# A change to a kernel

A Trainium2 kernel in raw Bass. Each change is traced through the code before it is run; then its result is given, and at the end why.

## The inputs

From the reference program:

~~~python
D_MODEL = 1024
BATCH = 1
SEQ = 1024
DEPTH = 1
CHUNK = 64
HEAD_DIM = 64
HEAD_UNIT = D_MODEL // (4 * HEAD_DIM)
SB_HEADS = HEAD_UNIT
DIFF_HEADS = HEAD_UNIT
CA_HEADS = HEAD_UNIT
SB_WIDTH = SB_HEADS * HEAD_DIM
DIFF_WIDTH = DIFF_HEADS * 2 * HEAD_DIM
CA_WIDTH = CA_HEADS * HEAD_DIM
MIX_WIDTH = SB_WIDTH + DIFF_WIDTH + CA_WIDTH
QKV_WIDTH = 3 * MIX_WIDTH
Q_BLOCK = 128
CA_LEFT_CHUNKS = 8
CA_BAND = (CA_LEFT_CHUNKS + 1) * CHUNK
CA_REL_CLIP = 128
T5_BUCKETS = 32
T5_MAX_DIST = 256
N_GROUPS = 4
EXPERTS_PER_GROUP = 8
N_EXPERTS = N_GROUPS * EXPERTS_PER_GROUP
TOP_K_INNER = 2
D_EXPERT = 512
MOE_BLOCK = 128
EPS = 1e-6
kernel_name = "hybrid_sb_diff_chunk_hmoe"
_drawn_inputs = setup_inputs
def setup_inputs(seed: int = 0) -> dict:
    key = jax.random.key(seed)
    ks = jax.random.split(key, 20)
    f32 = jnp.float32
    def nrm(k, shape, scale):
        return jax.random.normal(k, shape, f32) * scale
    return {
        'x': nrm(ks[0], (BATCH, SEQ, D_MODEL), 1.0),
        't5_bias': nrm(ks[1], (T5_BUCKETS, DIFF_HEADS), 0.1),
        'attn_norm': 1.0 + nrm(ks[2], (DEPTH, D_MODEL), 0.02),
        'w_in': nrm(ks[3], (DEPTH, D_MODEL, QKV_WIDTH), D_MODEL ** -0.5),
        'diff_qk_norm': 1.0 + nrm(ks[4], (DEPTH, 2, HEAD_DIM), 0.02),
        'diff_lambda': nrm(ks[5], (DEPTH, 4, HEAD_DIM), 0.1),
        'diff_subln': 1.0 + nrm(ks[6], (DEPTH, 2 * HEAD_DIM), 0.02),
        'ca_qk_norm': 1.0 + nrm(ks[7], (DEPTH, 2, HEAD_DIM), 0.02),
        'ca_rel_bias': nrm(ks[8], (DEPTH, 2 * CA_REL_CLIP + 1, CA_HEADS), 0.1),
        'w_out': nrm(ks[9], (DEPTH, MIX_WIDTH, D_MODEL), MIX_WIDTH ** -0.5),
        'ffn_norm': 1.0 + nrm(ks[10], (DEPTH, D_MODEL), 0.02),
        'router_group_w': nrm(ks[11], (DEPTH, D_MODEL, N_GROUPS), D_MODEL ** -0.5),
        'router_group_b': nrm(ks[12], (DEPTH, N_GROUPS), 0.01),
        'router_expert_w': nrm(ks[13], (DEPTH, D_MODEL, N_EXPERTS), D_MODEL ** -0.5),
        'router_expert_b': nrm(ks[14], (DEPTH, N_EXPERTS), 0.01),
        'expert_w_gate': nrm(ks[15], (DEPTH, N_EXPERTS, D_MODEL, D_EXPERT), D_MODEL ** -0.5),
        'expert_w_up': nrm(ks[16], (DEPTH, N_EXPERTS, D_MODEL, D_EXPERT), D_MODEL ** -0.5),
        'expert_w_down': nrm(ks[17], (DEPTH, N_EXPERTS, D_EXPERT, D_MODEL), D_EXPERT ** -0.5),
    }
def setup_inputs(seed=0):
    import zlib
    import numpy as np
    out = dict(_drawn_inputs(seed))
    spreads = {}
    factors = {'ca_qk_norm': 8.0,
     'ca_rel_bias': 20.58,
     'router_group_b': 12.213,
     'router_expert_b': 15.423,
     'diff_subln': 3.133,
     'ffn_norm': 3.533}
    for name, (base, spread) in spreads.items():
        noise = np.random.default_rng([zlib.crc32(name.encode()), seed]).standard_normal(out[name].shape)
        drawn = base * np.exp(spread * noise) if base else spread * noise
        out[name] = __import__('jax').numpy.asarray(drawn.astype(out[name].dtype))
    for name, factor in factors.items():
        out[name] = (out[name] * factor).astype(out[name].dtype)
    return out
~~~

## The kernel

This version passes the check below. Parts that the changes do not touch are left out, as marked.

~~~python
import math
from contextlib import ExitStack
import numpy as np
import concourse.bass as bass
from concourse import mybir
ALU = mybir.AluOpType
ACT = mybir.ActivationFunctionType
AX = mybir.AxisListType
F32 = mybir.dt.float32
F32R = mybir.dt.float32r
BF16 = mybir.dt.bfloat16
I32 = mybir.dt.int32
U32 = mybir.dt.uint32
P = 128
BANK = 512
# ... lines 16 to 19 left out
HEAD = 64
# ... lines 21 to 23 left out
BAND = 4
TOP = 2
# ... lines 26 to 43 left out
def hybrid_block(nc, x, t5_bias, attn_norm, w_in, diff_qk_norm, diff_lambda, diff_subln, ca_qk_norm,
                 ca_rel_bias, w_out, ffn_norm, group_w, group_b, expert_w, expert_b, w_gate, w_up, w_down, out):
    _, S, D = x.shape
    QKV = w_in.shape[2]
    NE, _, DE = w_gate.shape[1:]
    NG = group_w.shape[2]
    EG = NE // NG
    T = S // P
    KD = D // P
    KE = DE // P
    CH = QKV // BANK
    NR = NG + NE
    NB = NE + TOP * S // P
    SBW = D // 4
# ... lines 58 to 61 left out
    SB_PAIRS, DF_PAIRS, CA_PAIRS = SBW // P, 2 * SBW // P, SBW // P
# ... lines 63 to 70 left out
    y_rows = nc.dram_tensor("y_rows", [TOP * S, D], F32).ap()
    with ExitStack() as ctx:
        def sb(name, shape, dt=F32):
            return ctx.enter_context(nc.sbuf_tensor(name, shape, dt))
        def sem(name):
            return ctx.enter_context(nc.semaphore(name))
        ARENA = 49152
        arena = sb("arena", [P, ARENA])
# ... lines 79 to 84 stand in the diff
            if dt != F32:
                v = v.bitcast(dt)
            if len(dims) == 1:
                return v
            names = "abcd"[:len(dims)]
            sizes = {c: d for c, d in zip(names[1:], dims[1:])}
            return v.rearrange(f"p ({' '.join(names)}) -> p {' '.join(names)}", **sizes)
        proj = part(0, T, QKV)
        x_all = part(16384, T, D)
        aT_hi = rounded("aT_hi", 24576, KD, S)
        merged = part(24576, T, D)
# ... lines 96 to 103 left out
        lam_in = part(4 * QKV + 3 * BANK + CA_LINE + 1, 4 * HEAD)
        lam_junk = part(4 * QKV + 3 * BANK + CA_LINE + 1 + 4 * HEAD, HEAD)
        lines_in = part(5 * QKV - 304, T5_BUCKETS + 2 * CLIP + 1)[0:NH]
        q_stage, k_stage = part(32768, T, P), part(33792, T, P)
        squares = part(32768, 2, T, P)
        qT_hi, qT_lo = rounded("qT_hi", 34816, S), rounded("qT_lo", 35840, S)
        kT_hi, kT_lo = rounded("kT_hi", 36864, S), rounded("kT_lo", 37888, S)
        df_bias = part(38912, S)
# ... lines 112 to 142 stand in the diff
        subln = sb("subln", [P, 2 * HEAD])
        qk_gain = sb("qk_gain", [P, 4])
        lam_sum = sb("lam_sum", [P, 2])
# ... lines 146 to 192 left out
        blk_end = sb("blk_end", [P, NE])
        blk_start = sb("blk_start", [P, NE])
        rank = sb("rank", [P, TOP, T])
        rank_i = sb("rank_i", [P, TOP, T], I32)
        hi_i = sb("hi_i", [P, TOP, T], I32)
        lo_i = sb("lo_i", [P, TOP, T], I32)
        hi_f = sb("hi_f", [P, TOP, T])
        lo_f = sb("lo_f", [P, TOP, T])
        first_blk = sb("first_blk", [P, TOP, T])
        blk = sb("blk", [P, TOP, T])
        empty = sb("empty", [P, NB])
# ... lines 204 to 210 stand in the diff
        def banks(first, n):
            return psum[:, first:first + n, :].rearrange("p a b -> p (a b)")
        s_const = sem("s_const")
        s_ident = sem("s_ident")
        s_waits_met = sem("s_waits_met")
        s_pool_const = sem("s_pool_const")
        s_lines_in = sem("s_lines_in")
        s_lines = sem("s_lines")
        s_lines_out = sem("s_lines_out")
        s_dve_const = sem("s_dve_const")
        s_lam_sum = sem("s_lam_sum")
        s_lam_exp = sem("s_lam_exp")
        s_lam = sem("s_lam")
        s_x = [sem(f"s_x{i}") for i in range(4)]
        n_sq = sem("n_sq"); n_ms = sem("n_ms"); n_rstd = sem("n_rstd"); n_a = sem("n_a")
        n_tp = sem("n_tp"); n_aT_act = sem("n_aT_act"); n_aT_dve = sem("n_aT_dve")
        n_aT_lo = n_aT_dve
        w_landed = [sem(f"w_landed{i}") for i in range(2)]
        w_hi = sem("w_hi"); w_lo = sem("w_lo"); w_half_used = sem("w_half_used")
        acc_ready = sem("acc_ready"); acc_act = sem("acc_act"); acc_dve = sem("acc_dve")
        def attention_sems(kind):
# ... lines 232 to 236 left out
            used = {"sb": set(names) - {"squared", "qk_ms_ready", "qk_rstd_ready", "bias_landed", "bias_ready",
                                        "summed", "inverse", "mixed", "yd_ready", "yd_ss_ready", "yd_ms_ready",
                                        "yd_rstd_ready", "merged_ready"},
                    "df": set(names) - {"abs_done", "exp_done", "lp_ready", "sp_ready", "sp_masked", "scanned",
                                        "w_exp"},
                    "ca": set(names) - {"abs_done", "exp_done", "lp_ready", "sp_ready", "sp_masked", "scanned",
                                        "w_exp", "mixed", "yd_ready", "yd_ss_ready", "yd_ms_ready",
# ... lines 244 to 250 stand in the diff
        c_fT_act = sem("c_fT_act"); c_fT_dve = sem("c_fT_dve"); c_lg = sem("c_lg"); c_logits = sem("c_logits")
# ... lines 252 to 263 stand in the diff
            def __init__(self, kind, s, q, k, v, o, pairs):
                self.kind, self.s, self.q, self.k, self.v, self.o, self.pairs = kind, s, q, k, v, o, pairs
                self.units = 2 * T
                self.results = T if kind == "df" else 2 * T
            def tile(self, r):
                return r if self.kind == "df" else r // 2
            def keys(self, t):
                first = max(0, t - BAND) if self.kind == "ca" else 0
# ... lines 272 to 279 left out
        DF = Plan("df", DFS, DF_Q, DF_K, DF_V, DF_O, DF_PAIRS)
        CA = Plan("ca", CAS, CA_Q, CA_K, CA_V, CA_O, CA_PAIRS)
        def cols(first, p, width=P, step=P):
            return bass.ds(p * step + first, width)
        def wait_alone(eng, semaphore, value):
            eng.wait_ge(semaphore, value)
            eng.sem_inc(s_waits_met, 1)
        def wait_slot(eng, a, p, r, slots):
            back = r - slots if r >= slots else max(i for i in range(a.results) if i % slots == r % slots)
            g = len(a.groups(back)) - 1
            before, per = a.group_no(g, back)
# ... lines 291 to 293 left out
        def _(sp):
# ... lines 295 to 301 left out
            for h in range(2):
                sp.dma_start(w_in_ring[:, h, :, :], w_in_tiles[h, :, :, 0:BANK]).then_inc(w_landed[h], 16)
            with sp.Fori(1, CH) as c:
                for h in range(2):
# ... lines 306 to 309 left out
                    sp.dma_start(w_in_ring[:, h, :, :], w_in_tiles[h, :, :, bass.ds(c * BANK, BANK)]).then_inc(w_landed[h], 16)
            def bias_loads(a, line, tiles):
                with sp.Fori(0, a.pairs) as p:
                    sp.wait_ge(a.s["z_read"], p * a.units + 2)
                    for m, tile in enumerate(tiles):
                        src = bass.AP(line.tensor, (p * len(tiles) + m) * line.shape[1], [[1, P], [1, tile.shape[1]]])
                        sp.dma_start(tile, src).then_inc(a.s["bias_landed"], 16)
            sp.wait_ge(n_a, T)
            sp.dma_start(attn_gain[:, :], ffn_norm.to_broadcast([P, D])).then_inc(s_gain, 16)
            sp.wait_ge(s_lines_out, 32)
            sp.wait_ge(acc_act, (CH + 1) * T // 2)
# ... lines 321 to 355 stand in the diff
            for i in range(4):
                sp.wait_ge(s_y[i], 48)
# ... lines 358 to 364 left out
        def _(pe):
            for a in (SB, DF, CA):
# ... lines 367 to 374 stand in the diff
                    last = pe.transpose(psum[:, first_bank + k // 4, (k % 4) * P:(k % 4 + 1) * P],
                                        src[:, k * P:(k + 1) * P], ident[:, :])
                return last
            with pe.Fori(0, T // 2) as i:
# ... lines 379 to 383 left out
            def split_product(out, pairs, start, stop):
                n = 0
                for l_hi, l_lo, r_hi, r_lo in pairs:
                    for lhs, rhs in ((l_hi, r_hi), (l_hi, r_lo), (l_lo, r_hi)):
                        last = pe.matmul(out, lhs, rhs, start=start and n == 0,
                                         stop=stop and n == 3 * len(pairs) - 1)
                        n += 1
                return last
            pe.wait_ge(n_aT_act, 2 + T)
            pe.wait_ge(n_aT_lo, 2 + T)
            with pe.Fori(0, CH) as c:
                for h in range(2):
                    pe.wait_ge(w_lo, c * 2 + (h + 1))
                    for t in range(T):
                        if h == 0:
                            pe.wait_ge(acc_act if t % 2 == 0 else acc_dve, c * (T // 2) + (t // 2 + 1))
                        rows = range(h * KD // 2, (h + 1) * KD // 2)
# ... lines 401 to 418 left out
            def logits_of(a, p, u):
                t, m = u // 2, u % 2
                first, n = a.keys(t)
                pe.wait_ge(a.s["z_read"], p * a.units + (u + 1))
                rows = slice(HEAD * m, HEAD * (m + 1))
# ... lines 424 to 430 left out
            def transpose_weights(a, p, r, weights):
                pe.wait_ge(a.s["p_ready"], p * a.results + (r + 1))
                groups = a.groups(r)
                for g, tiles in enumerate(groups):
                    before, per = a.group_no(g, r)
# ... lines 436 to 440 left out
            def result_of(a, p, r):
                first, n = a.keys(a.tile(r))
# ... lines 443 to 446 left out
                for g, tiles in enumerate(groups):
                    before, per = a.group_no(g, r)
# ... lines 449 to 474 left out
            pe.wait_ge(DFS["merged_ready"], DF.pairs * DF.results)
# ... lines 476 to 484 left out
            pe.wait_ge(CAS["o_read"], 2 + CA.pairs * CA.results)
            def merged_tile(i, j):
# ... lines 487 to 502 stand in the diff
                transpose_tile(f_buf[:, j % 2, :], 4).then_inc(c_ftp, 1)
            def router_tile(i, j):
                pe.wait_ge(c_fT_act, i * 2 + (j + 1))
                pe.wait_ge(c_fT_dve, i * 2 + (j + 1))
# ... lines 507 to 513 stand in the diff
            with pe.Fori(0, T // 2 - 1) as i:
                for j in (1, 2):
# ... lines 516 to 534 left out
            pe.wait_ge(r_vals, 1)
# ... lines 536 to 543 left out
            def gather_tp(b):
                pe.wait_ge(xg_landed, b * 16 + 16)
                for k in range(KD):
# ... lines 547 to 589 stand in the diff
            act.sem_inc(n_sq, 1)
            act.sem_inc(c_sq, 1)
            act.sem_inc(acc_act, T // 2)
            for a in (SB, DF, CA):
                act.sem_inc(a.s["pt_sb0"], 1)
            act.sem_inc(SBS["o_read"], 2)
            act.sem_inc(c_mT_act, 1)
            act.sem_inc(y_act, 1)
# ... lines 598 to 652 left out
            def copy_pt0(a, p, r):
                before, per = a.group_no(0, r)
# ... lines 655 to 718 left out
            act.wait_ge(DFS["merged_ready"], DF.pairs * DF.results)
            def ca_pair(p, after):
                high_qk(CA, p, qk_gain[:, 2:3], qk_gain[:, 3:4])
                for s in range(CA.units + 2):
                    if s >= 2:
                        copy_pt0(CA, p, s - 2)
                    if s < CA.units:
# ... lines 726 to 731 stand in the diff
            act.wait_ge(CAS["o_read"], 2 + CA.pairs * CA.results)
# ... lines 733 to 739 stand in the diff
                act.activation(out_junk, h2[:, bass.ds(i * 2 + j, 1), :].rearrange("p a b -> p (a b)"), ACT.Square,
                               accum_out=ss[:, bass.ds(i * 2 + j, 1)]).then_inc(c_sq, 1)
            def store_f(i, j):
                act.wait_ge(c_f, i * 2 + (j + 1))
                act.wait_ge(c_fsaved, i * 32 + 16 * (j + 2))
                act.dma_start(f_rows[bass.ds(i * 2 * P + j * P, P), :], f_buf[:, j % 2, :]).then_inc(c_fsaved, 16)
            def copy_fT(i, j):
                act.wait_ge(c_ftp, i * 2 + (j + 1))
                act.copy(fT[:, 0:4, :], psum[:, 4, :].rearrange("p (a b) -> p a b", a=4)).then_inc(c_fT_act, 1)
# ... lines 749 to 761 left out
            copy_fT(T // 2 - 1, 1)
            act.wait_ge(r_gexp_in, 1)
# ... lines 764 to 798 stand in the diff
            dve.sem_inc(acc_dve, T // 2)
            for a in (SB, DF, CA):
                dve.sem_inc(a.s["pt_sb1"], 1)
                dve.sem_inc(a.s["z_read"], 2)
            for a in (DF, CA):
                dve.sem_inc(a.s["o_read"], 2)
                dve.sem_inc(a.s["qk_ms_ready"], 2)
            dve.sem_inc(c_mT_dve, 1)
            dve.sem_inc(c_h2, 2)
            dve.sem_inc(c_logits, 1)
            dve.sem_inc(y_dve, 1)
            dve.memset(ones[:, :], 1.0)
            dve.memset(mhalf[:, :], -0.5).then_inc(s_dve_const, 1)
            def low_aT(t):
                high = aT_hi[:, :, t * P:(t + 1) * P]
# ... lines 814 to 867 left out
            def copy_pt1(a, p, r):
                if len(a.groups(r)) < 2:
                    return
                before, per = a.group_no(1, r)
# ... lines 872 to 882 left out
            def biased(a, p, u, slot, stat, m, tile):
                t = u // 2
                first, n = a.keys(t)
# ... lines 886 to 892 left out
                dve.wait_ge(a.s["bias_landed"], p * 16 * len(tiles) + 16 * len(tiles))
# ... lines 894 to 974 left out
            dve.wait_ge(DFS["merged_ready"], DF.pairs * DF.results)
            def ca_pair(p, after):
                low_qk(CA, p, qk_gain[:, 2:3], qk_gain[:, 3:4])
                mask_bias(CA, p, ca_bias)
                dve.wait_ge(CAS["bias_ready"], p + 1)
                for s in range(CA.units + 3):
# ... lines 981 to 985 left out
                    if 1 <= s <= CA.units:
                        dve.wait_ge(CAS["p_ready"], p * CA.units + s)
# ... lines 988 to 993 stand in the diff
                        dve.wait_ge(CAS["inverse"], p * CA.results + (r + 1))
                        dve.tensor_scalar(merged[:, r // 2, cols(CA_O + HEAD * (r % 2), p, HEAD)],
                                          psum[:, 6 + r % 2, 0:HEAD], inv[:, r % 4, 0:1], None, ALU.mult) \
                            .then_inc(CAS["o_read"], 1)
            with dve.Fori(0, CA.pairs - 1) as p:
                ca_pair(p, (CA, p + 1))
            ca_pair(CA.pairs - 1, None)
            def row(tensor, i, j):
                return tensor[:, bass.ds(i * 2 + j, 1), :].rearrange("p a b -> p (a b)")
            dve.wait_ge(CAS["o_read"], 2 + CA.pairs * CA.results)
            dve.wait_ge(s_pool_const, 1)
            dve.wait_ge(s_gain, 32)
            dve.wait_ge(s_x_again, 32)
# ... lines 1007 to 1014 stand in the diff
                    dve.wait_ge(c_acc, i * 4 + (2 * j + n + 5))
                    dve.tensor_tensor(half, psum[:, 2 + n, :], half, ALU.add).then_inc(c_h2, 1)
            def copy_fT(i, j):
                dve.wait_ge(c_ftp, i * 2 + (j + 1))
                dve.tensor_copy(fT[:, 4:8, :], psum[:, 5, :].rearrange("p (a b) -> p a b", a=4)).then_inc(c_fT_dve, 1)
# ... lines 1020 to 1027 left out
            def router_logits(i, j):
                dve.wait_ge(c_lg, i * 2 + (j + 1))
                dve.tensor_tensor(row(logits, i, j), psum[:, 6, 0:NR], b_r[:, :], ALU.add).then_inc(c_logits, 1)
# ... lines 1031 to 1048 left out
            def step(ins, told=None):
                if told is not None:
                    ins.then_inc(told, 1)
                    dve.wait_ge(told, 1)
                else:
                    steps[0] += 1
                    ins.then_inc(r_dve, 1)
                    dve.wait_ge(r_dve, steps[0])
            def over(ap, axis, n):
                dims = [list(d) for d in ap.ap]
# ... lines 1059 to 1116 left out
            for c in range(TOP):
                step(dve.tensor_tensor(pos_hot[:, c, :, :], over(iota_f[:, :], 0, T), over(lo_f[:, c, :], 1, P),
                                       ALU.is_equal))
                step(dve.tensor_tensor(blk_hot[:, c, :, :], over(iota_f[:, 0:NB], 0, T), over(blk[:, c, :], 1, NB),
                                       ALU.is_equal))
# ... lines 1122 to 1128 stand in the diff
            dve.wait_ge(r_rows, 1)
            told = psum[:, 2, 0:3 * NB].rearrange("p (a b) -> p a b", a=3)
            step(dve.tensor_scalar(empty[:, :], told[:, 0, :], 0.0, 65536.0, ALU.is_equal, ALU.mult))
            step(dve.scalar_tensor_tensor(empty[:, :], told[:, 0, :], 1.0, empty[:, :], ALU.subtract, ALU.add))
            step(dve.scalar_tensor_tensor(row_f[:, 0, :], told[:, 1, :], float(P), empty[:, :], ALU.mult, ALU.add))
# ... lines 1134 to 1164 stand in the diff
                                         ALU.add).then_inc(f_part, 1)
                dve.wait_ge(f_part, t + 1)
# ... lines 1167 to 1169 left out
        def _(pool):
            pool.sem_inc(c_fsaved, 32)
# ... lines 1172 to 1199 left out
            def stage_plain(a, p, n):
                first, stage = ((a.q, q_stage), (a.k, k_stage))[n]
# ... lines 1202 to 1206 left out
            def stage_normed(a, p, part_no):
                n, h = part_no // 2, part_no % 2
                first, stage = ((a.q, q_stage), (a.k, k_stage))[n]
# ... lines 1210 to 1243 left out
            def df_pair(p, after):
                for s in range(T + 4):
                    if 3 <= s < T + 3:
                        t = s - 3
                        pool.wait_ge(DFS["yd_ms_ready"], p * T + (t + 1))
                        pool.tensor_tensor(yd_rstd[:, t % 2:t % 2 + 1], yd_ms[:, t % 2:t % 2 + 1], mhalf[:, 0:1],
                                           ALU.pow).then_inc(DFS["yd_rstd_ready"], 1)
                    if s == 3:
                        pool.wait_ge(DFS["k_tp"], p + 1)
# ... lines 1253 to 1257 left out
            df_pair(DF.pairs - 1, (CA, 0))
            pool.wait_ge(DFS["merged_ready"], DF.pairs * DF.results)
            with pool.Fori(0, CA.pairs - 1) as p:
                pool.wait_ge(CAS["k_tp"], p + 1)
                root_mean_squares(CA, p + 1)
                for n in range(4):
                    stage_normed(CA, p + 1, n)
# ... lines 1265 to 1278 stand in the diff
                    inverse_root(i, j)
            for j in range(2):
# ... lines 1281 to 1286 left out
            def gather(b):
                pool.tensor_copy(tok_col[:, :], row_i[:, 0, bass.ds(b, 1)]).then_inc(tok_ready, 1)
                wait_alone(pool, tok_ready, b + 1)
                pool.indirect_dma_start(out=xg, out_offset=None, in_=f_rows,
                                        in_offset=bass.IndirectOffsetOnAxis(ap=tok_col[:, 0:1], axis=0),
                                        bounds_check=S - 1, oob_is_err=False).then_inc(xg_landed, 16)
            def scatter(b):
                pool.wait_ge(y_act, b + 2)
                pool.wait_ge(y_dve, b + 2)
# ... lines 1296 to 1300 left out
            last_b = pool.value_load(last_i[0:1, 0:1], min_val=NE - 1, max_val=NB - 2)
# ... lines 1302 to 1331 left out
~~~

## The check

Each version is built for the chip and then run in the instruction-level simulator with its race detector on. The run must end, and the outputs must be finite and agree with the reference within bounds. A version can fail by a data race, a semaphore race, a deadlock, NaN or inf, wrong values, a read of memory that it has not written, or a refusal by the build. The simulator fills memory that was never written with NaN and refuses most reads of bytes that still belong to an earlier tile.

## Change 1, to the kernel above

~~~diff
--- before.py
+++ after.py
@@ -79,6 +79,8 @@
         arena_at = nc.sbuf_base - 4 * ARENA
         def rounded(name, first, *dims):
             return nc.alloc_sbuf_tensor_at(name, [P, *dims], F32R, offset=arena_at + 4 * first)
+        def whole(name, first, *dims):
+            return nc.alloc_sbuf_tensor_at(name, [P, *dims], F32, offset=arena_at + 4 * first)
         def part(first, *dims, dt=F32):
             n = int(np.prod(dims)) * (2 if dt == BF16 else 4) // 4
             v = arena[:, first:first + n]
@@ -112,31 +114,35 @@
         ca_bias = [part(39936, CA_W), part(48128, CA_W)]
         work = part(40960, 6, S)
         pt_sb = part(47104, 2, BANK)
-        w_out_sb = part(0, KD, D)
+        w_out_in = whole("w_out_in", 0, T, QKV)[:, :, 0:D]
+        w_out_r = rounded("w_out_r", 0, T, QKV)
+        w_out_lo, w_out_hi = w_out_r[:, :, 0:D], w_out_r[:, :, D:2 * D]
+        m_stage = [part((6 + i) * QKV + 2 * D, D) for i in range(2)]
+        out_junk = part(5 * QKV + 2 * D, D)
         h2 = part(32768, T, D)
-        m_stage = part(22528, 2, D)
-        mT = part(40960, 2, KD, P)
-        f_buf = part(43008, 2, D)
-        fT = part(45056, KD, P)
-        out_junk = part(46080, D)
-        gu_ring = part(0, 2, KD, 2 * DE)
-        gu_first = part(8192, KD, 2 * DE)
-        dn_ring = part(2 * KD * 2 * DE, 3, KE, D)
+        mT_hi = [rounded(f"mT_hi{i}", 40960 + i * D, KD, P) for i in range(2)]
+        mT_lo = [rounded(f"mT_lo{i}", 43008 + i * D, KD, P) for i in range(2)]
+        f_buf = part(45056, 2, D)
+        fT = part(47104, KD, P)
+        UNITS = 6
+        unit_in = [part(u * 4096, KE, BANK) for u in range(UNITS)]
+        unit_lo_w = [rounded(f"unit_lo_w{u}", u * 4096, KE, BANK) for u in range(UNITS)]
+        unit_hi_w = [rounded(f"unit_hi_w{u}", u * 4096 + 2048, KE, BANK) for u in range(UNITS)]
         xg = part(40960, D)
-        xT = part(41984, KD, P)
-        silu = part(43008, DE)
-        hid = part(43520, DE)
-        hT = part(44032, KE, P)
-        y_sb = part(44544, D)
+        xT_hi, xT_lo = rounded("xT_hi", 41984, KD, P), rounded("xT_lo", 43008, KD, P)
+        hT_hi, hT_lo = rounded("hT_hi", 44032, KE, P), rounded("hT_lo", 44544, KE, P)
+        y_sb = part(45056, D)
+        silu = part(46080, DE)
+        hid = part(46592, DE)
         pos_hot = part(28672, TOP, T, P, dt=BF16)
         blk_hot = part(29696, TOP, T, NB)
         blk_vals = part(30464, TOP, T, 3 * NB, dt=BF16).rearrange("p c t (a b) -> p c t a b", a=3)
         hot = part(31616, TOP, T, NE)
         picked = part(32128, TOP, T, NE)
-        be_cmp = part(45568, NB, NE)[0:1]
-        e_all = part(47104, T, NG, EG)
-        row_f = part(47488, 2, NB)
-        logits = part(47616, T, NR)
+        be_cmp = part(24576, NB, NE)[0:1]
+        e_all = part(48128, T, NG, EG)
+        row_f = part(48384, 2, NB)
+        logits = part(48480, T, NR)
         y_tiles = part(0, T, TOP, D)
         ident = sb("ident", [P, P])
         attn_gain = sb("attn_gain", [P, D])
@@ -204,7 +210,7 @@
         row_i = sb("row_i", [P, 2, NB], I32)
         be_f = sb("be_f", [1, NB])
         be_i = sb("be_i", [1, NB], I32)
-        last_i = sb("last_i", [1, 1], I32)
+        last_i = sb("last_i", [1, 2], I32)
         tok_col = sb("tok_col", [P, 1], I32)
         row_col = sb("row_col", [P, 1], I32)
         psum = ctx.enter_context(nc.psum_tensor("psum", [P, 8, BANK], F32))
@@ -244,7 +250,7 @@
                                         "yd_rstd_ready", "merged_ready"}}[kind]
             return {n: sem(f"{kind}_{n}") for n in names if n in used}
         SBS, DFS, CAS = attention_sems("sb"), attention_sems("df"), attention_sems("ca")
-        s_wout = sem("s_wout"); s_x_again = sem("s_x_again")
+        s_wout = sem("s_wout"); c_w_hi = sem("c_w_hi"); c_w_lo = sem("c_w_lo"); s_x_again = sem("s_x_again")
         c_stage = sem("c_stage"); c_tp = sem("c_tp"); c_mT_act = sem("c_mT_act"); c_mT_dve = sem("c_mT_dve")
         c_acc = sem("c_acc"); c_h2 = sem("c_h2"); c_sq = sem("c_sq"); c_ms = sem("c_ms"); c_rstd = sem("c_rstd")
         c_f = sem("c_f"); c_fsaved = sem("c_fsaved"); c_ftp = sem("c_ftp")
@@ -252,12 +258,14 @@
         r_dve = sem("r_dve"); r_gexp_in = sem("r_gexp_in"); r_gexp = sem("r_gexp"); r_esec_in = sem("r_esec_in")
         r_esec = sem("r_esec"); r_hot = sem("r_hot"); r_counted = sem("r_counted"); r_vals = sem("r_vals")
         r_rows = sem("r_rows"); r_table = sem("r_table"); r_idx = sem("r_idx"); s_gain = sem("s_gain")
-        gate_landed = sem("gate_landed"); up_landed = sem("up_landed"); down_landed = sem("down_landed")
+        unit_landed = [(w_landed[0], CH), (w_landed[1], CH), (DFS["bias_landed"], DF_PAIRS),
+                       (CAS["bias_landed"], 2 * CA_PAIRS), (s_wout, 1), (sem("unit_landed5"), 0)]
+        unit_hi = sem("unit_hi"); unit_lo = sem("unit_lo"); unit_used = sem("unit_used")
         tok_ready = sem("tok_ready"); row_ready = sem("row_ready"); xg_zero = sem("xg_zero"); xg_landed = sem("xg_landed")
         x_tp = sem("x_tp"); xT_act = sem("xT_act"); xT_dve = sem("xT_dve")
-        g_ready = sem("g_ready"); u_ready = sem("u_ready"); silu_ready = sem("silu_ready")
+        silu_ready = sem("silu_ready"); hT_high = sem("hT_high")
         h_ready = sem("h_ready"); h_tp = sem("h_tp"); hT_ready = sem("hT_ready")
-        y_ready = sem("y_ready"); y_act = sem("y_act"); y_dve = sem("y_dve"); y_stored = sem("y_stored")
+        y_act = sem("y_act"); y_dve = sem("y_dve"); y_stored = sem("y_stored")
         s_y = s_x
         f_part = sem("f_part"); f_out = sem("f_out"); out_stored = sem("out_stored")
         class Plan:
@@ -321,35 +329,36 @@
             sp.wait_ge(acc_dve, (CH + 1) * T // 2)
             bias_loads(DF, t5_line, [df_bias])
             bias_loads(CA, ca_line, ca_bias)
+            sp.wait_ge(DFS["merged_ready"], DF.pairs * DF.results)
+            sp.dma_start(w_out_in, w_out[0].rearrange("(k p) n -> p k n", p=P)).then_inc(s_wout, 16)
             sp.wait_ge(CAS["o_read"], 2 + CA.pairs * CA.results)
-            sp.dma_start(w_out_sb, w_out[0].rearrange("(k p) n -> p k n", p=P)).then_inc(s_wout, 16)
             for j in range(2):
                 half = T // 2 * P
                 sp.dma_start(h2[:, j * (T // 2):(j + 1) * (T // 2), :],
                              x_rows[j * half:(j + 1) * half, :].rearrange("(t p) d -> p t d", p=P)).then_inc(s_x_again, 16)
-            sp.dma_start(gu_first[:, :, 0:DE], w_gate[0, 0].rearrange("(k p) n -> p k n", p=P)).then_inc(gate_landed, 16)
-            sp.dma_start(gu_first[:, :, DE:2 * DE], w_up[0, 0].rearrange("(k p) n -> p k n", p=P)).then_inc(up_landed, 16)
-            sp.dma_start(dn_ring[:, 0, :, :], w_down[0, 0].rearrange("(k p) n -> p k n", p=P)).then_inc(down_landed, 16)
+            def load_unit(u, e):
+                if u < 4:
+                    src = (w_gate, w_up)[u // 2][0, e, :, :].rearrange("(h k p) n -> h p k n", p=P, h=2)[u % 2]
+                else:
+                    src = w_down[0, e, :, :].rearrange("(k p) n -> p k n", p=P)[:, :, (u - 4) * BANK:(u - 3) * BANK]
+                sp.dma_start(unit_in[u], src).then_inc(unit_landed[u][0], 16)
+            sp.wait_ge(c_acc, 4 + 2 * T)
+            for u in range(4):
+                load_unit(u, 0)
             sp.wait_ge(r_idx, 1)
-            sp.wait_ge(c_acc, 4 + 2 * T)
             last_b = sp.value_load(last_i[0:1, 0:1], min_val=NE - 1, max_val=NB - 2)
             with sp.Fori(1, last_b + 1) as b:
-                e = sp.value_load(be_i[0:1, bass.ds(b, 1)], min_val=0, max_val=NE - 1)
-                slot = (b + 1) % 2
-                sp.wait_ge(xg_landed, b * 16 + 16)
-                wait_alone(sp, u_ready, b)
-                sp.wait_ge(gate_landed, b * 16)
-                sp.dma_start(gu_ring[:, slot, :, 0:DE], w_gate[0, e, :, :].rearrange("(k p) n -> p k n", p=P)) \
-                    .then_inc(gate_landed, 16)
-                sp.wait_ge(up_landed, b * 16)
-                sp.dma_start(gu_ring[:, slot, :, DE:2 * DE], w_up[0, e, :, :].rearrange("(k p) n -> p k n", p=P)) \
-                    .then_inc(up_landed, 16)
-                sp.wait_ge(y_ready, b * 2)
-                sp.wait_ge(down_landed, b * 16)
-                sp.dma_start(dn_ring[:, b % 3, :, :], w_down[0, e, :, :].rearrange("(k p) n -> p k n", p=P)) \
-                    .then_inc(down_landed, 16)
-            sp.wait_ge(y_stored, last_b * 16 + 16)
-            sp.wait_ge(y_ready, last_b * 2 + 6)
+                for u in range(UNITS):
+                    if u in (0, 4):
+                        e = sp.value_load(be_i[0:1, bass.ds(b if u == 0 else b - 1, 1)], min_val=0, max_val=NE - 1)
+                    wait_alone(sp, unit_used, b * UNITS + (u + 1 - UNITS))
+                    load_unit(u, e)
+            e = sp.value_load(be_i[0:1, bass.ds(last_b, 1)], min_val=0, max_val=NE - 1)
+            for u in (4, 5):
+                wait_alone(sp, unit_used, last_b * UNITS + (u + 1))
+                load_unit(u, e)
+            wait_alone(sp, y_stored, last_b * 16 + 16)
+            sp.wait_ge(unit_used, last_b * UNITS + (UNITS + 2))
             y_t = y_rows.rearrange("(t c p) d -> p t c d", p=P, c=TOP)
             for i in range(4):
                 sp.dma_start(y_tiles[:, i, :, :], y_t[:, i, :, :]).then_inc(s_y[i], 16)
@@ -367,8 +376,6 @@
                 for g in range(2):
                     pe.sem_inc(a.s[f"pt{g}"], a.group_no(g, 0)[1])
             pe.sem_inc(c_acc, 4)
-            pe.sem_inc(u_ready, 1)
-            pe.sem_inc(y_ready, 4)
             pe.wait_ge(s_ident, 2)
             def transpose_tile(src, first_bank):
                 for k in range(KD):
@@ -487,16 +494,16 @@
                 pe.wait_ge(c_stage, i * 2 + (j + 1))
                 pe.wait_ge(c_mT_act, i * 2 + (j + 1))
                 pe.wait_ge(c_mT_dve, i * 2 + (j + 1))
-                transpose_tile(m_stage[:, j % 2, :], 0).then_inc(c_tp, 1)
+                transpose_tile(m_stage[j % 2], 0).then_inc(c_tp, 1)
             def out_tile(i, j):
                 pe.wait_ge(c_mT_act, i * 2 + (j + 2))
                 pe.wait_ge(c_mT_dve, i * 2 + (j + 2))
                 for n in range(2):
                     pe.wait_ge(c_h2, i * 4 + (2 * j + n + 1))
-                    for k in range(KD):
-                        last = pe.matmul(psum[:, 2 + n, :], mT[:, j % 2, k, :], w_out_sb[:, k, n * BANK:(n + 1) * BANK],
-                                         start=(k == 0), stop=(k == KD - 1))
-                    last.then_inc(c_acc, 1)
+                    cs = slice(n * BANK, (n + 1) * BANK)
+                    split_product(psum[:, 2 + n, :], [(mT_hi[j % 2][:, k, :], mT_lo[j % 2][:, k, :], w_out_hi[:, k, cs],
+                                                       w_out_lo[:, k, cs]) for k in range(KD)],
+                                  start=True, stop=True).then_inc(c_acc, 1)
             def f_tile(i, j):
                 pe.wait_ge(c_f, i * 2 + (j + 1))
                 pe.wait_ge(c_logits, i * 2 + (j + 1))
@@ -507,7 +514,7 @@
                 for k in range(KD):
                     last = pe.matmul(psum[:, 6, 0:NR], fT[:, k, :], w_r[:, k, :], start=(k == 0), stop=(k == KD - 1))
                 last.then_inc(c_lg, 1)
-            pe.wait_ge(s_wout, 16)
+            pe.wait_ge(c_w_lo, KD)
             merged_tile(0, 0)
             merged_tile(0, 1)
             out_tile(0, 0)
@@ -547,43 +554,41 @@
                     last = pe.transpose(psum[:, 4 + k // 4, (k % 4) * P:(k % 4 + 1) * P], xg[:, k * P:(k + 1) * P],
                                         ident[:, :])
                 last.then_inc(x_tp, 1)
-            def gate_up(b, slot):
+            def unit_product(u, i, bank, high, low_part, start, stop):
+                pe.wait_ge(unit_lo, i + 1)
+                split_product(psum[:, bank, :], [(high[:, k, :], low_part[:, k, :], unit_hi_w[u][:, k, :], unit_lo_w[u][:, k, :])
+                                                 for k in range(KE)], start=start, stop=stop).then_inc(unit_used, 1)
+            def gate_up(b):
                 pe.wait_ge(xT_act, b + 1)
                 pe.wait_ge(xT_dve, b + 1)
-                for part_no, landed, ready in ((0, gate_landed, g_ready), (1, up_landed, u_ready)):
-                    pe.wait_ge(landed, b * 16 + 16)
-                    for k in range(KD):
-                        last = pe.matmul(psum[:, part_no, :], xT[:, k, :],
-                                         gu_ring[:, slot, k, part_no * DE:(part_no + 1) * DE],
-                                         start=(k == 0), stop=(k == KD - 1))
-                    last.then_inc(ready, 1)
+                for u in range(4):
+                    rows = slice(u % 2 * KE, (u % 2 + 1) * KE)
+                    unit_product(u, b * UNITS + u, u // 2, xT_hi[:, rows, :], xT_lo[:, rows, :], u % 2 == 0, u % 2 == 1)
             def hidden_tp(b):
                 pe.wait_ge(h_ready, b + 1)
                 for k in range(KE):
                     last = pe.transpose(psum[:, 6, k * P:(k + 1) * P], hid[:, k * P:(k + 1) * P], ident[:, :])
                 last.then_inc(h_tp, 1)
-            def down(b, slot):
+            def down(b, i):
                 pe.wait_ge(hT_ready, b + 1)
-                pe.wait_ge(down_landed, b * 16 + 16)
                 pe.wait_ge(y_act, b + 1)
                 pe.wait_ge(y_dve, b + 1)
                 for n in range(2):
-                    for k in range(KE):
-                        last = pe.matmul(psum[:, 2 + n, :], hT[:, k, :], dn_ring[:, slot, k, n * BANK:(n + 1) * BANK],
-                                         start=(k == 0), stop=(k == KE - 1))
-                    last.then_inc(y_ready, 1)
+                    unit_product(4 + n, i + n, 2 + n, hT_hi[:, :, :], hT_lo[:, :, :], True, True)
             pe.wait_ge(r_idx, 1)
             last_b = pe.value_load(last_i[0:1, 0:1], min_val=NE - 1, max_val=NB - 2)
             gather_tp(0)
-            gate_up(0, 1)
+            gate_up(0)
+            pe.wait_ge(unit_used, 4)
+            pe.sem_inc(unit_used, 2)
             gather_tp(1)
             with pe.Fori(1, last_b + 1) as b:
                 hidden_tp(b - 1)
-                gate_up(b, (b + 1) % 2)
+                gate_up(b)
                 gather_tp(b + 1)
-                down(b - 1, (b + 2) % 3)
+                down(b - 1, b * UNITS + 4)
             hidden_tp(last_b)
-            down(last_b, last_b % 3)
+            down(last_b, last_b * UNITS + UNITS)
         @block.scalar
         def _(act):
             act.sem_inc(n_aT_act, 2)
@@ -726,6 +731,9 @@
                         exp_rows(CA, p, s, s % 4, s % 4, 0)
                     if s == 4 and after:
                         squares_of(*after)
+                    if 4 <= s < 4 + KD and not after:
+                        act.wait_ge(s_wout, 16)
+                        act.copy(w_out_hi[:, s - 4, :], w_out_in[:, s - 4, :]).then_inc(c_w_hi, 1)
             with act.Fori(0, CA.pairs - 1) as p:
                 ca_pair(p, (CA, p + 1))
             ca_pair(CA.pairs - 1, None)
@@ -733,7 +741,7 @@
             def copy_mT(i, j):
                 act.wait_ge(c_tp, i * 2 + (j + 1))
                 act.wait_ge(c_acc, i * 4 + (2 * j + 2))
-                act.copy(mT[:, j % 2, 0:4, :], psum[:, 0, :].rearrange("p (a b) -> p a b", a=4)).then_inc(c_mT_act, 1)
+                act.copy(mT_hi[j % 2][:, :, :], banks(0, 2).rearrange("p (a b) -> p a b", a=KD)).then_inc(c_mT_act, 1)
             def square_sum(i, j):
                 act.wait_ge(c_h2, i * 4 + (2 * j + 4))
                 act.wait_ge(c_sq, i * 2 + (j + 1))
@@ -764,35 +772,60 @@
             act.activation(g_exp[:, :, :], g_exp[:, :, :], ACT.Exp).then_inc(r_gexp, 1)
             act.wait_ge(r_esec_in, 1)
             act.activation(e_sec[:, :], e_gap[:, :], ACT.Exp).then_inc(r_esec, 1)
+            def high_unit(u, times):
+                landed, before = unit_landed[u]
+                act.wait_ge(landed, times * 16 + before * 16)
+                act.copy(unit_hi_w[u][:, :, :], unit_in[u]).then_inc(unit_hi, 1)
             def copy_xT(b):
                 act.wait_ge(x_tp, b + 1)
-                act.copy(xT[:, 0:4, :], psum[:, 4, :].rearrange("p (a b) -> p a b", a=4)).then_inc(xT_act, 1)
+                act.copy(xT_hi[:, :, :], banks(4, 2).rearrange("p (a b) -> p a b", a=KD)).then_inc(xT_act, 1)
             def silu_of(b):
-                act.wait_ge(g_ready, b + 1)
+                act.wait_ge(unit_used, b * UNITS + 2)
                 act.activation(silu, psum[:, 0, :], ACT.Silu).then_inc(silu_ready, 1)
             def copy_hT(b):
                 act.wait_ge(h_tp, b + 1)
-                act.copy(hT, psum[:, 6, :].rearrange("p (a b) -> p a b", a=KE)).then_inc(hT_ready, 1)
-            def copy_y(b, first=False):
-                act.wait_ge(y_ready, b * 2 + 5)
+                act.copy(hT_hi[:, :, :], psum[:, 6, :].rearrange("p (a b) -> p a b", a=KE)).then_inc(hT_high, 1)
+            def copy_y(b, i, first=False):
+                act.wait_ge(unit_used, i + 1)
                 if not first:
                     act.wait_ge(y_stored, b * 16)
                 act.copy(y_sb[:, 0:BANK], psum[:, 2, :]).then_inc(y_act, 1)
+            def pass_of(b, first=False, final=False):
+                copy_hT(b)
+                high_unit(4, b + 1)
+                high_unit(5, b + 1)
+                silu_of(b + 1)
+                if not final:
+                    high_unit(0, b + 3)
+                    high_unit(1, b + 3)
+                copy_xT(b + 2)
+                if not final:
+                    high_unit(2, b + 3)
+                copy_y(b, b * UNITS + (UNITS + 4), first)
+                if not final:
+                    high_unit(3, b + 3)
+            for u in range(4):
+                high_unit(u, 1)
+            act.wait_ge(unit_hi, 4)
+            act.sem_inc(unit_hi, 2)
             act.wait_ge(r_idx, 1)
             last_b = act.value_load(last_i[0:1, 0:1], min_val=NE - 1, max_val=NB - 2)
+            before_last = act.value_load(last_i[0:1, 1:2], min_val=NE - 2, max_val=NB - 3)
             copy_xT(0)
             silu_of(0)
+            high_unit(0, 2)
+            high_unit(1, 2)
             copy_xT(1)
-            def block_of(b, first=False):
-                copy_hT(b)
-                silu_of(b + 1)
-                copy_xT(b + 2)
-                copy_y(b, first)
-            block_of(0, first=True)
-            with act.Fori(1, last_b) as b:
-                block_of(b)
+            high_unit(2, 2)
+            high_unit(3, 2)
+            pass_of(0, first=True)
+            with act.Fori(1, before_last) as b:
+                pass_of(b)
+            pass_of(before_last, final=True)
             copy_hT(last_b)
-            copy_y(last_b)
+            for u in (4, 5):
+                high_unit(u, last_b + 1)
+            copy_y(last_b, last_b * UNITS + UNITS)
         @block.vector
         def _(dve):
             dve.sem_inc(n_aT_dve, 2)
@@ -988,6 +1021,11 @@
                         dve.reciprocal(inv[:, (s - 1) % 4, 0:1], total[:, (s - 1) % 4, 0:1]).then_inc(CAS["inverse"], 1)
                     if s == 5 and after:
                         mean_squares(*after)
+                    if 5 <= s < 5 + KD and not after:
+                        k = s - 5
+                        dve.wait_ge(c_w_hi, k + 1)
+                        dve.tensor_tensor(w_out_lo[:, k, :], w_out_in[:, k, :], w_out_hi[:, k, :].bitcast(F32),
+                                          ALU.subtract).then_inc(c_w_lo, 1)
                     if s >= 3:
                         r = s - 3
                         dve.wait_ge(CAS["o_ready"], p * CA.results + (r + 1))
@@ -1007,8 +1045,9 @@
             def copy_mT(i, j):
                 dve.wait_ge(c_tp, i * 2 + (j + 1))
                 dve.wait_ge(c_acc, i * 4 + (2 * j + 2))
-                dve.tensor_copy(mT[:, j % 2, 4:8, :], psum[:, 1, :].rearrange("p (a b) -> p a b", a=4)) \
-                    .then_inc(c_mT_dve, 1)
+                dve.wait_ge(c_mT_act, i * 2 + (j + 2))
+                dve.tensor_tensor(mT_lo[j % 2][:, :, :], banks(0, 2).rearrange("p (a b) -> p a b", a=KD),
+                                  mT_hi[j % 2][:, :, :].bitcast(F32), ALU.subtract).then_inc(c_mT_dve, 1)
             def residual(i, j):
                 for n in range(2):
                     half = h2[:, bass.ds(i * 2 + j, 1), n * BANK:(n + 1) * BANK].rearrange("p a b -> p (a b)")
@@ -1122,7 +1161,9 @@
                 step(dve.tensor_scalar(blk_vals[:, c, :, 0, :], blk_hot[:, c, :, :], part_id[:, 0:1], None, ALU.mult))
                 step(dve.tensor_tensor(blk_vals[:, c, :, 1, :], blk_hot[:, c, :, :], over(tile_id[:, :], 1, NB), ALU.mult))
                 step(dve.tensor_scalar(blk_vals[:, c, :, 2, :], blk_hot[:, c, :, :], float(c), None, ALU.mult))
-            step(dve.tensor_scalar(last_i[0:1, 0:1], blk_end[0:1, NE - 1:NE], 1.0, None, ALU.subtract), r_vals)
+            for n in range(2):
+                last = dve.tensor_scalar(last_i[0:1, n:n + 1], blk_end[0:1, NE - 1:NE], float(n + 1), None, ALU.subtract)
+            step(last, r_vals)
             step(dve.tensor_tensor(be_cmp[:, :, :], over(blk_end[0:1, :], 0, NB), over(iota_f[0:1, 0:NB], 1, NE), ALU.is_le))
             step(dve.tensor_reduce(be_f[:, :], be_cmp[:, :, :], AX.X, ALU.add))
             step(dve.tensor_scalar(be_i[:, :], be_f[:, :], float(NE - 1), None, ALU.min), r_idx)
@@ -1134,31 +1175,64 @@
             step(dve.scalar_tensor_tensor(row_f[:, 1, :], told[:, 1, :], float(P), row_f[:, 0, :], ALU.mult, ALU.add))
             step(dve.scalar_tensor_tensor(row_f[:, 1, :], told[:, 2, :], float(P), row_f[:, 1, :], ALU.mult, ALU.add))
             step(dve.tensor_copy(row_i[:, :, :], row_f[:, :, :]), r_table)
-            def copy_xT(b):
-                dve.wait_ge(x_tp, b + 1)
-                dve.tensor_copy(xT[:, 4:8, :], psum[:, 5, :].rearrange("p (a b) -> p a b", a=4)).then_inc(xT_dve, 1)
+            def low_unit(u, i):
+                dve.wait_ge(unit_hi, i + 1)
+                dve.tensor_tensor(unit_lo_w[u][:, :, :], unit_in[u], unit_hi_w[u][:, :, :].bitcast(F32), ALU.subtract) \
+                    .then_inc(unit_lo, 1)
+            def low_xT(b):
+                dve.wait_ge(xT_act, b + 1)
+                dve.tensor_tensor(xT_lo[:, :, :], banks(4, 2).rearrange("p (a b) -> p a b", a=KD),
+                                  xT_hi[:, :, :].bitcast(F32), ALU.subtract).then_inc(xT_dve, 1)
+            def low_hT(b):
+                dve.wait_ge(hT_high, b + 1)
+                dve.tensor_tensor(hT_lo[:, :, :], psum[:, 6, :].rearrange("p (a b) -> p a b", a=KE),
+                                  hT_hi[:, :, :].bitcast(F32), ALU.subtract).then_inc(hT_ready, 1)
             def hidden(b):
-                dve.wait_ge(u_ready, b + 2)
+                dve.wait_ge(unit_used, b * UNITS + 4)
                 dve.wait_ge(silu_ready, b + 1)
                 dve.tensor_tensor(hid, silu, psum[:, 1, :], ALU.mult).then_inc(h_ready, 1)
-            def copy_y(b, first=False):
-                dve.wait_ge(y_ready, b * 2 + 6)
+            def copy_y(b, i, first=False):
+                dve.wait_ge(unit_used, i + 1)
                 if not first:
                     dve.wait_ge(y_stored, b * 16)
                 dve.tensor_copy(y_sb[:, BANK:2 * BANK], psum[:, 3, :]).then_inc(y_dve, 1)
+            def pass_of(b, first=False, final=False):
+                low_hT(b)
+                low_unit(4, b * UNITS + (UNITS + 4))
+                low_unit(5, b * UNITS + (UNITS + 5))
+                if not final:
+                    low_unit(0, b * UNITS + 2 * UNITS)
+                hidden(b + 1)
+                if not final:
+                    low_unit(1, b * UNITS + (2 * UNITS + 1))
+                low_xT(b + 2)
+                if not final:
+                    low_unit(2, b * UNITS + (2 * UNITS + 2))
+                copy_y(b, b * UNITS + (UNITS + 5), first)
+                if not final:
+                    low_unit(3, b * UNITS + (2 * UNITS + 3))
+            for u in range(4):
+                low_unit(u, u)
+            dve.wait_ge(unit_lo, 4)
+            dve.sem_inc(unit_lo, 2)
             dve.wait_ge(r_idx, 1)
             last_b = dve.value_load(last_i[0:1, 0:1], min_val=NE - 1, max_val=NB - 2)
-            copy_xT(0)
+            before_last = dve.value_load(last_i[0:1, 1:2], min_val=NE - 2, max_val=NB - 3)
+            low_xT(0)
+            low_unit(0, UNITS)
             hidden(0)
-            copy_xT(1)
-            def block_of(b, first=False):
-                hidden(b + 1)
-                copy_xT(b + 2)
-                copy_y(b, first)
-            block_of(0, first=True)
-            with dve.Fori(1, last_b) as b:
-                block_of(b)
-            copy_y(last_b)
+            low_unit(1, UNITS + 1)
+            low_xT(1)
+            low_unit(2, UNITS + 2)
+            low_unit(3, UNITS + 3)
+            pass_of(0, first=True)
+            with dve.Fori(1, before_last) as b:
+                pass_of(b)
+            pass_of(before_last, final=True)
+            low_hT(last_b)
+            for n in range(2):
+                low_unit(4 + n, last_b * UNITS + (UNITS + n))
+            copy_y(last_b, last_b * UNITS + (UNITS + 1))
             for t in range(T):
                 dve.wait_ge(s_y[t % 4], 16 * (t // 4 + 3))
                 dve.scalar_tensor_tensor(h2[:, t, :], y_tiles[:, t, 0, :], gates[:, t, 0:1], h2[:, t, :], ALU.mult,
@@ -1265,14 +1339,14 @@
             pool.wait_ge(CAS["o_read"], 2 + CA.pairs * CA.results)
             def stage_merged(i, j):
                 pool.wait_ge(c_tp, i * 2 + (j - 1))
-                pool.tensor_copy(m_stage[:, j % 2, :], merged[:, bass.ds(i * 2 + j, 1), :].rearrange("p a b -> p (a b)")) \
+                pool.tensor_copy(m_stage[j % 2], merged[:, bass.ds(i * 2 + j, 1), :].rearrange("p a b -> p (a b)")) \
                     .then_inc(c_stage, 1)
             def inverse_root(i, j):
                 pool.wait_ge(c_ms, i * 2 + (j + 1))
                 pool.tensor_tensor(rstd[:, bass.ds(i * 2 + j, 1)], ms[:, bass.ds(i * 2 + j, 1)], mhalf[:, 0:1],
                                    ALU.pow).then_inc(c_rstd, 1)
             for j in range(2):
-                pool.tensor_copy(m_stage[:, j, :], merged[:, j, :]).then_inc(c_stage, 1)
+                pool.tensor_copy(m_stage[j], merged[:, j, :]).then_inc(c_stage, 1)
             with pool.Fori(0, T // 2 - 1) as i:
                 for j in range(2):
                     stage_merged(i, j + 2)
~~~

### Trace

1. Hunks in order.
- `whole` makes an F32 alias at an arena offset.
- Layout: `w_out_in`/`w_out_lo` take columns 0:1024 and `w_out_hi` columns 1024:2048 of the eight 3072-word `proj` rows. `m_stage`, `out_junk`, `mT_*`, `f_buf`, `fT`, six 4096-word units, `xT_*`, `hT_*`, `y_sb`, `silu`, `hid`, `be_cmp`, `e_all`, `row_f` and `logits` move or are split.
- `last_i` gains a second element.
- Semaphores: six go; `c_w_hi`, `c_w_lo`, `unit_landed5`, `unit_hi`, `unit_lo`, `unit_used` and `hT_high` come. Five old ones are reused as `unit_landed`.
- SP: `w_out` loads earlier; experts load as six units.
- PE: split products on banks 0 to 3.
- ACT: high parts. DVE: low parts and the second `last_i` value.
- Pool: `m_stage[j]`.

2. Sizes: T=8, KD=8, KE=4, CH=6, QKV=3072, NR=36, NB=48, DF_PAIRS=4, CA_PAIRS=2. Upper arena in words: `mT_hi` 40960–43008, `mT_lo` to 45056, `f_buf` to 47104, `fT` to 48128, `e_all` to 48384, `row_f` to 48480, `logits` to 48768, below 49152. Expert phase: `xg` 40960, `xT_hi` 41984, `xT_lo` 43008, `hT_hi` 44032, `hT_lo` 44544, `y_sb` 45056, `silu` 46080, `hid` 46592–47104. Buffers live together do not overlap.

3. Does the early `w_out` load hit live data? SP waits `DFS["merged_ready"]` in full, so SB and DF are finished. Columns 0:2048 must then hold nothing of CA. SB takes 768 columns and DF 1536, so CA would start at 2304 if the kinds stand in that order; the `CA_Q` lines are left out. `m_stage` and `out_junk` use columns 2048:3072, first written after `CAS["o_read"]`, which covers either layout for them.

4. Can `act.wait_ge(s_wout, 16)` stop the last CA pair? SP's `bias_loads(CA)` waits `z_read` 2, then 18, which pair 0 alone supplies. The `w_out` DMA follows as the last pair begins. ACT copies k=0..7 at s=4..11 of 18 trips; DVE subtracts at s=5..12 of 19. DVE at s already waits `p_ready` for exp s-1, and the ACT copy for that k directly follows that exp. No cycle arises. PE's `c_w_lo` ≥ 8 follows all eight subtractions, each after its high copy.

5. Is `w_out_lo` over `w_out_in` safe? Input and output have the same address and step, and ACT has read row k before `c_w_hi` reaches k+1. Each F32R operand is written by ACT or DVE through an F32R view.

6. `mT`: ACT reads banks 0 and 1, then DVE reads them after `c_mT_act` ≥ 2i+j+2 (the count starts at 1). So the two engines never share a bank at once, the collision the Trainium skill's PSUM page warns of. The next transpose waits for both counts. Tile n overwrites `mT_hi[n%2]` after `c_acc` ≥ 2n+2, which is tile n-2 complete, with 4 preset.

7. Do first unit loads hit anything? Units 0–3 fill words 0–16384 after `c_acc` ≥ 4+2T, when PE has finished with `w_out`. `out_junk` (17408) lies in unit 4 and `m_stage` (20480, 23552) in unit 5. Those load only after `unit_used` 5 and 6, which descend through `unit_lo` and `unit_hi` from ACT past its last square.

8. Landing baselines. `w_landed[h]` received one load plus Fori(1,6): 6. DF bias: 4 loads. CA bias: 2×2 = 4. `s_wout`: 1. The constants agree. Could two loads of a unit share one count, the hazard on the Trainium skill's DMA page? A reload waits for the PE product, which followed DVE, ACT and the full landing; only one is in flight.

9. Numbering of products. PE issues 0..3, adds 2, then for b=1: 6..9 and down 10,11; for b: 6b..6b+3 and 6b+4,6b+5; finally 6L+6,6L+7. DVE `low_unit`: 0..3, +2, 6..9, pass 0: 10,11,12..15; pass b: 6b+10..6b+15; final pass 6L+4,6L+5; tail 6L+6,6L+7. ACT increments in that same unit order. Its `times` values are 1, 2, then b+3 for gate/up, and b+1 for down.

10. SP: unit u<4 of block b waits 6b+u-5, the count after block b-1's product of u. For b=1 that is 1..4; for b=10 it is 55..58. Unit 4 waits 6b-1, which is down(b-2); at b=1 that is 5, met by the PE's +2. Tail waits are 6L+5 and 6L+6. The final total is 6L+8, as SP awaits before `y_tiles`.

11. Is there a deadlock in a middle pass b? ACT `high_unit(4,b+1)` needs SP's wait 6b+5, down(b-1), which PE issued before `hidden_tp(b)`; `copy_hT(b)` already passed that. `silu_of(b+1)` needs 6b+8: PE wants `unit_lo` 6b+7 and 6b+8, made in pass b-1. DVE `low_unit(3)` of pass b-1 stands behind `copy_y(b-1)`, hence down(b-1), which precedes gate_up(b+1) on PE. `high_unit(0,b+3)` waits for a load at 6b+7, already met. DVE `low_unit(0)` precedes `hidden(b+1)` and only needs that ACT copy. The pool loop is mostly left out; its printed waits `y_act`, `y_dve` keep their counts.

12. Buffer reuse across blocks. Bank 0 and bank 1: gate_up(b+1) follows `h_ready` b+1, after silu and `hidden`. Banks 4,5: gather_tp(b+1) follows `xT_dve` b+1. Bank 6: hidden_tp(b) follows down(b-1), which waited `hT_ready`. `hT_hi`, `hT_lo`: rewritten after `h_tp` b+1, behind down(b-1). `xT_*`: rewritten after `x_tp`, behind the earlier gate_up; MATMULs complete in program order by the Trainium skill. `hid`: `low_hT(b)` precedes `hidden(b+1)`. `silu`: `copy_hT(b)` precedes `silu_of(b+1)`. Banks 2,3: `y_act`, `y_dve` b+1, preset 1.

13. `y_sb` and `silu` lie on `f_buf`. Gathers read `f_rows`, so the stores should have landed before `xg_landed`; the pool's waiting line there is left out. The chain from `xg_landed` through PE orders ACT and DVE.

14. `last_i`: two DVE writes, the second carrying `r_vals`; the readers on SP, PE, ACT and DVE wait `r_idx`, later still. `before_last` = L-1, so passes are 0, 1..L-2, L-1. L ≥ 31 keeps these distinct. `be_cmp` at 24576–26112 is the merged area, read out by pool before the last `c_acc`; routing buffers start at 28672.

15. Shapes: `"(h k p) n -> h p k n"` gives 128×4×512, and `rows` selects the matching xT blocks. Down slices are 128×4×512. Each product is 512 columns, one bank; the gate and up products have `start` on u%2==0 and `stop` on u%2==1, the down products have both, no other group in that bank between. Names that were removed no longer occur in printed lines. Net one extra semaphore; the total is not printed.

16. Weighing: no step found a fault. The riskiest access is the `w_out` write under the last CA pair, closed on the SB/DF side by `sp.wait_ge(DFS["merged_ready"], ...)` and on the CA side only by the unseen column layout. The counts agree at first, middle and last trips. The forecast is a pass, with residual doubt on hidden lines and the semaphore total.

Verdict before the run: it passes the check (chance of passing: 80 in 100).

### Result

The version passed the check.

## Why change 1 passed

A near version failed with a semaphore race:

~~~text
SemaphoreRace: DVE (I-5551) waits for semaphore $232 unit_hi >= 1, which can be met by Activation (I-3734) (incremented it to 1) and also by Activation (I-3741) (incremented it to 6): on hardware the wait may pass after either.
~~~

From that version to this one:

~~~diff
--- before.py
+++ after.py
@@ -358,5 +358,5 @@
                 wait_alone(sp, unit_used, last_b * UNITS + (u + 1))
                 load_unit(u, e)
-            sp.wait_ge(y_stored, last_b * 16 + 16)
+            wait_alone(sp, y_stored, last_b * 16 + 16)
             sp.wait_ge(unit_used, last_b * UNITS + (UNITS + 2))
             y_t = y_rows.rearrange("(t c p) d -> p t c d", p=P, c=TOP)
@@ -580,4 +580,5 @@
             gather_tp(0)
             gate_up(0)
+            pe.wait_ge(unit_used, 4)
             pe.sem_inc(unit_used, 2)
             gather_tp(1)
@@ -806,4 +807,5 @@
             for u in range(4):
                 high_unit(u, 1)
+            act.wait_ge(unit_hi, 4)
             act.sem_inc(unit_hi, 2)
             act.wait_ge(r_idx, 1)
@@ -1212,4 +1214,5 @@
             for u in range(4):
                 low_unit(u, u)
+            dve.wait_ge(unit_lo, 4)
             dve.sem_inc(unit_lo, 2)
             dve.wait_ge(r_idx, 1)
~~~

The easiest break is the hand-made jump in the unit counters. ACT's four `high_unit(u, 1)` copies bring `unit_hi` to 4, and `act.sem_inc(unit_hi, 2)` skips the two down units. The line that holds it is `act.wait_ge(unit_hi, 4)` before that increment.

The near version lacked it. Its message says DVE's wait for `unit_hi >= 1` can be met by I-3734, which brought it to 1, or by I-3741, which brought it to 6. These are the first copy and the `sem_inc`: only the first copy brings the count to 1, and only 4+2 gives 6. The Trainium skill's PSUM page says a sequencer instruction waits only for earlier ones to be dispatched, not completed. An early +2 would let `low_unit(0, 0)` and `low_unit(1, 1)` subtract `unit_hi_w` before ACT has written it.

With the wait, the +2 runs only after all four copies have counted, so values 1 to 4 can come only from copies. `dve.wait_ge(unit_lo, 4)` and `pe.wait_ge(unit_used, 4)` guard their jumps in the same way; a version lacking only one of those is not shown, nor one without only the `wait_alone` on `y_stored`, the fourth line that differs.

On a chip. No chip run of this version is shown, and a pass in the simulator leaves that open.

The trace in hindsight. The forecast was right, but the decisive risk was never tested. Step 9 records "+2" and step 10 "met by the PE's +2" as arithmetic, without asking whether the increment can overtake the four counted instructions or citing the three waits for 4. Step 16 ranks the `w_out` write as riskiest instead.

Steps 3, 11 and 13 leaned on left-out lines (`CA` columns, the pool loop, the `f_rows` store wait). Step 15 left the semaphore total open. The simulator pass settles these for the check: no race, no refusal by the build.

To carry over. Where a change adds a bare `sem_inc` to a counter that completing engine instructions of the same engine also raise, check, for each wait that does not count it, that it is ordered after that wait or after the increments which that wait counts; a wait for their full count placed before it gives the second. Agreeing totals do not show which increment meets a wait.
